# A change to a kernel

A Trainium2 kernel in raw Bass. Each change is traced through the code before it is run; then its result is given, and at the end why.

## The inputs

From the reference program:

~~~python
D_MODEL = 1024
BATCH = 1
SEQ = 512
DEPTH = 1
DEC_BATCH = 8
DEC_SEQ = 4
PAST_LEN = 2048
PAGE_SIZE = 128
HEAD_DIM = 64
ATTN_WIDTH = D_MODEL // 2
ATTN_HEADS = ATTN_WIDTH // HEAD_DIM
SSM_WIDTH = D_MODEL - ATTN_WIDTH
SSM_GROUP_CH = 16
SSM_GROUPS = SSM_WIDTH // SSM_GROUP_CH
SSM_STATE = 64
WINDOWS = (128, 512, 2048)
DILATIONS = (1, 4, 16)
MAX_WINDOW = 2048
N_BUCKETS = 32
MAX_EXACT = 16
BUCKET_MAX_DIST = 2048
N_EXPERT_GROUPS = 4
EXPERTS_PER_GROUP = 4
EXPERT_TOP_K = 2
D_EXPERT = 512
NORM_EPS = 1e-6
DT_MIN = 1e-3
DT_MAX = 1e-1
F32 = jnp.float32
kernel_name = "hymba_dilated_s5_hmoe_step"
~~~

The reference program's inputs, by name, type and shape:

~~~text
x_prompt: float32 [1, 512, 1024]
x_sample: float32 [8, 4, 1024]
c_prompt: float32 [1, 1024]
c_sample: float32 [8, 1024]
cache_k: float32 [1, 8, 2048, 8, 64]
cache_v: float32 [1, 8, 2048, 8, 64]
state_ssm_re: float32 [1, 8, 32, 64]
state_ssm_im: float32 [1, 8, 32, 64]
rel_bias: float32 [32, 8]
ada_w: float32 [1, 1024, 6144]
ada_b: float32 [1, 6144]
norm1_g: float32 [1, 1024]
w_in: float32 [1, 1024, 2048]
ssm_a_re: float32 [1, 32, 64]
ssm_a_im: float32 [1, 32, 64]
ssm_log_dt: float32 [1, 32]
ssm_b_re: float32 [1, 32, 64, 16]
ssm_b_im: float32 [1, 32, 64, 16]
ssm_c_re: float32 [1, 32, 16, 64]
ssm_c_im: float32 [1, 32, 16, 64]
ssm_d: float32 [1, 32, 16]
glu_a: float32 [1, 32, 16, 16]
glu_b: float32 [1, 32, 16, 16]
attn_out_g: float32 [1, 512]
ssm_out_g: float32 [1, 512]
w_out: float32 [1, 1024, 1024]
norm2_g: float32 [1, 1024]
router_g_w: float32 [1, 1024, 4]
router_g_b: float32 [1, 4]
router_e_w: float32 [1, 4, 1024, 4]
router_e_b: float32 [1, 4, 4]
w_gate: float32 [1, 4, 4, 1024, 512]
w_up: float32 [1, 4, 4, 1024, 512]
w_down: float32 [1, 4, 4, 512, 1024]
final_norm_g: float32 [1024]
~~~

## The kernel

This version passes the check below. Parts that the changes do not touch are left out, as marked.

~~~python
from contextlib import ExitStack
import numpy as np
import concourse.bass as bass
from concourse import mybir
F32 = mybir.dt.float32
U32 = mybir.dt.uint32
I32 = mybir.dt.int32
ALU = mybir.AluOpType
ACT = mybir.ActivationFunctionType
AX = mybir.AxisListType
P = 128
D = 1024
KD = D // P
SEQ = 512
NSEQ, TDEC = 8, 4
NS = NSEQ * TDEC
NTOK = SEQ + NS
TW = [P] * (SEQ // P) + [NS]
NT = len(TW)
QT = SEQ // P
# ... lines 21 to 25 left out
BUCKETS, MAX_EXACT = 32, 16
GRP, GC, ST = 32, 16, 64
STT = GRP * ST // P
CH = 128
NG, EPG = 4, 4
NE = NG * EPG
FE = 512
EPS = 1e-6
EXTRA = 8
NTILE = NE + EXTRA
NEG = -1.0e30
CROWS = [r for r in range(PAST) if r >= PAST - WINDOWS[1] or r % DILATIONS[2] < TDEC]
CK = len(CROWS)
CB = CK // P
DK = CK + NS
SLOT = 4096
# ... lines 42 to 92 left out
    cols, at = {}, 0
# ... lines 94 to 97 left out
    return np.concatenate(list(blocks.values()), axis=1), cols
# ... lines 99 to 112 left out
class Order:
    def __init__(self, eng, sem, base=0):
        self.eng, self.sem, self.n = eng, sem, base
    def __call__(self, ins):
        ins.then_inc(self.sem, 1)
        self.n += 1
        self.eng.wait_ge(self.sem, self.n)
# ... lines 120 to 123 left out
def _build(nc, I, O, ctx):
    B0 = 16512
    def at(name, shape, off, dt=F32):
        assert off % 32 == 0 and B0 + off + 4 * int(np.prod(shape[1:])) <= 229368, name
        return nc.alloc_sbuf_tensor_at(name, shape, dt, offset=B0 + off)
    def sem(name):
        return ctx.enter_context(nc.semaphore(name))
    RING, E, C, SM = 0, 65536, 98304, 98304 + 6656
    HT, QK, V, U = 106496, 123904, 141312, 151552
    TAB, W = 160256, 176640
# ... lines 134 to 138 left out
    ering = [at(f"ering{i}", [P, SLOT], RING + 16384 * i) for i in range(R2)]
# ... lines 140 to 142 left out
    def cst(name, rows=P):
        a, b = CCOL[name]
        return const[0:rows, a:b]
    sm_at = [SM]
    def small(name, cols, rows=P, dt=F32):
# ... lines 148 to 157 left out
    stat = small("stat", 64)
# ... lines 159 to 198 left out
    x2 = at("x2", [P, NT, D], QK)
    mod3P = at("mod3P", [P, 3, D], QK + 20480)
    mod3S = at("mod3S", [NS, 3, D], TAB)
    xt3 = at("xt3", [P, 2, D], W)
    h2 = at("h2", [P, 2, D], W + 8192)
    pt1, pt2 = at("pt1", [P, 2, D], W + 16384), at("pt2", [P, D], W + 24576)
    rw = at("rw", [P, KD, 20], W + 28672)
    rb = at("rb", [1, 20], W + 29312)
    rt_at = [TAB + 12288]
    def rt(name, shape, dt=F32):
        n = int(np.prod(shape[1:])) * 4
        if rt_at[0] <= W < rt_at[0] + n:
            rt_at[0] = W + 29440
        t = at(name, shape, rt_at[0], dt)
        rt_at[0] += (n + 31) // 32 * 32
        return t
    lg = rt("logits", [P, NT, 20])
    g4a, g4b, g4c = [rt(n, [P, NT, 4]) for n in ("g4a", "g4b", "g4c")]
    ghot = rt("ghot", [P, NT, 4])
    gmax, gsum = rt("gmax", [P, NT]), rt("gsum", [P, NT])
    e16 = rt("e16", [P, NT, NE])
    esel, o1, o2 = [rt(n, [P, NT, 4]) for n in ("esel", "o1", "o2")]
    v1, v2, w1, w2 = [rt(n, [P, NT]) for n in ("v1", "v2", "w1", "w2")]
    E1, E2, M = [rt(n, [P, NT, NE]) for n in ("E1", "E2", "M")]
    pos = rt("pos", [P, NT, NE])
    cnt, nx, xb, nx2 = [rt(n, [P, NE]) for n in ("cnt", "nx", "xb", "nx2")]
    slot = rt("slotrow", [P, NT, NE])
    sl = [rt("slot0", [P, NT]), rt("slot1", [P, NT])]
    ms = [rt("inslot0", [P, NT]), rt("inslot1", [P, NT])]
    td = rt("tile_dist", [P, NT, NTILE])
    tt = [rt("tile_tok0", [P, NT, NTILE]), rt("tile_tok1", [P, NT, NTILE])]
    tm = rt("tile_tmp", [P, NT, NTILE])
    slot1h = at("slot1h", [P, 2, NT, P], HT + 8192)
    gidx = rt("gidx", [P, NTILE], U32)
    sidx = rt("sidx", [P, 2, NT], U32)
# ... lines 234 to 239 stand in the diff
    a_s = at("a_s", [P, 2, FE], W + 16384)
    a_t = at("a_t", [P, 2, FE], W + 20480)
# ... lines 242 to 248 stand in the diff
    g_d = nc.dram_tensor("g_d", [HEADS, 640], F32).ap()
    h2_d = nc.dram_tensor("h2_d", [NTOK, D], F32).ap()
    y_d = nc.dram_tensor("y_d", [NTILE * P, D], F32).ap()
    made = {}
    def s(name):
        if name not in made:
            made[name] = sem("s_" + name)
        return made[name]
    rfull = [sem(f"ring_full{i}") for i in range(R1)]
    efull = [sem(f"ering_full{i}") for i in range(R2)]
    s_x = [sem(f"x_full{i}") for i in range(2)]
    s_modst = [sem(f"mod_stored{i}") for i in range(2)]
    s_toep = [sem(f"toep_full{i}") for i in range(2)]
# ... lines 262 to 268 stand in the diff
        eng.wait_ge(rfull[i % R1], 16 * (i // R1 + 1))
    def used(eng, i):
        if i < IT_WIN:
            eng.wait_ge(s("ada"), i + 1)
        elif i < IT_OH:
            it = i - IT_WIN
            if it == 2:
                eng.wait_ge(s("v"), NT)
            else:
                eng.wait_ge(s("z"), 8 * (it + 1 - (it > 2)))
        elif i == IT_OH:
            eng.wait_ge(s("dbp"), 1)
        elif i < IT_WO:
# ... lines 282 to 288 stand in the diff
    @block.sync
    def _(sp):
        for dst, srcd in ((const[:, :], I["const"]), (par[:, :], I["par"]), (cT[:, :, :], I["cT"]),
                          (ctab33[:, :], I["tab33"]), (ohp[:, :], I["oh_prompt"]),
                          (ct[0][:, :, :], I["ct_re"]), (ct[1][:, :, :], I["ct_im"]),
                          (adab[:, :], I["ada_b"]),
                          (ngain[:, 0, :], I["norm1_g"].partition_broadcast(NC)),
                          (ngain[:, 1, :], I["norm2_g"].partition_broadcast(NC))):
            sp.dma_start(dst, srcd).then_inc(s("init"), 16)
        ada_v = I["ada_w"].rearrange("(k p) n -> p k n", p=P)
        win_v = I["w_in"].rearrange("(k p) n -> p k n", p=P)
        wo_v = I["w_out"].rearrange("(k p) n -> p k n", p=P)
        def item(i):
            if i >= R1:
                used(sp, i - R1)
            r = ring[i % R1]
            if i < IT_WIN:
                c = i - IT_ADA
                dst, src = r[:, :].rearrange("p (k n) -> p k n", k=KD), ada_v[:, :, 512 * c:512 * (c + 1)]
            elif i < IT_OH:
                c = i - IT_WIN
                dst, src = r[:, :].rearrange("p (k n) -> p k n", k=KD), win_v[:, :, 512 * c:512 * (c + 1)]
            elif i == IT_OH:
                dst, src = r[0:BUCKETS + 1, 0:TDEC * DK], I["oh_decode"]
            elif i < IT_WO:
                g, m = divmod(i - IT_KV, 8)
                n = 4 * g + m % 4
                dst, src = r[:, 0:4 * CK], I["cache_v" if m >= 4 else "cache_k"][n]
            else:
                c = i - IT_WO
                dst, src = r[:, :].rearrange("p (k n) -> p k n", k=KD), wo_v[:, :, 512 * c:512 * (c + 1)]
            sp.dma_start(dst, src).then_inc(rfull[i % R1], 16)
        def x_tile(j):
            if j >= 2:
                sp.wait_ge(s("h"), j - 1)
            sp.dma_start(xt[0:TW[j], j % 2, :], I["x"][tok(j), :]).then_inc(s_x[j % 2], 16)
        for i in range(8):
            item(i)
        sp.wait_ge(s("tables"), 1)
# ... lines 328 to 331 left out
        for b in range(2):
            sp.wait_ge(s_modst[b], 16 * N_ADA // 2)
        sp.wait_ge(s("btT"), 8)
        sp.dma_start(modP[:, :, :], mod_d[0:1, 0:2 * D].rearrange("a (v n) -> (a v) n", v=2)
                     .partition_broadcast(P)).then_inc(s("modld"), 16)
# ... lines 337 to 343 left out
        sp.wait_ge(s("gluo"), QT + 1)
        sp.wait_ge(s("dOp"), NSEQ)
        sp.wait_ge(s("attS"), 1)
        sp.wait_ge(s("kvst"), 48)
        sp.dma_start(mod3P[:, :, :], mod_d[0:1, 2 * D:5 * D].rearrange("a (v n) -> (a v) n", v=3)
                     .partition_broadcast(P)).then_inc(s("mod3"), 16)
        for t in range(TDEC):
            sp.dma_start(mod3S[t:NS:TDEC, :, :], mod_d[1:NC, 2 * D:5 * D].rearrange("a (v n) -> a v n", v=3))\
              .then_inc(s("mod3"), 16)
        sp.wait_ge(s("attT"), NT)
        sp.wait_ge(s("ssmst"), 48)
        sp.dma_start(rw[:, :, :], I["router_w"]).then_inc(s("mod3"), 16)
        sp.dma_start(rb[:, :], I["router_b"]).then_inc(s("mod3"), 16)
        for j in range(NT):
            if j >= 2:
                sp.wait_ge(s("x2"), j - 1)
            sp.dma_start(xt3[0:TW[j], j % 2, :], I["x"][tok(j), :]).then_inc(s_x3[j % 2], 16)
        done = (s("egate"), s("eup"), s("ey"))
        def expert(e, u):
            for w, (name, k) in enumerate((("w_gate", KD), ("w_up", KD), ("w_down", FE // P))):
                yield (w, ering[3 * u + w][:, :].rearrange("p (k n) -> p k n", k=k),
                       I[name][bass.ds(e, 1)].rearrange("a (k p) n -> p (a k) n", p=P))
        for u in range(2):
            for w, dst, src in expert(u, u):
                m = 3 * u + w
                if m < R1:
                    used(sp, N_ITEMS - R1 + (m - N_ITEMS) % R1)
                if m >= 4:
                    sp.wait_ge(s("yp"), 4 * QT + 1)
                sp.dma_start(dst, src).then_inc(efull[m], 16)
        with sp.Fori(1, NE // 2) as i:
            for u in range(2):
                for w, dst, src in expert(2 * i + u, u):
# ... lines 377 to 388 stand in the diff
            sp.wait_ge(s_fst[b], 16 * ((NT - b + 1) // 2))
    @block.gpsimd
    def _(pool):
        o = Order(pool, s("pool_order"))
# ... lines 393 to 395 left out
        for half in range(2):
            for r in range(4):
                for b, src in enumerate((bbr, bbi)):
                    if half == 0 and r == 0 and b == 0:
                        pool.wait_ge(s("bbar"), 1)
                    rows = slice(64 * half, 64 * half + 64)
                    c0 = 32 * r + GC * half
                    ins = pool.tensor_copy(bpad[b][rows, r::4, c0:c0 + GC], src[rows, r::4, :])
                    o(ins)
        pool.sem_inc(s("bpad"), 1)
        for n, c in enumerate((2, 3, 8, 9)):
# ... lines 407 to 411 left out
        for j in range(NT):
            w = TW[j]
            pool.wait_ge(s("hA"), j + 1)
            sh = modP[:, 0, :] if j < QT else modS[:, 0, :]
# ... lines 416 to 426 left out
        for h in range(HEADS):
            if h >= 2:
                pool.wait_ge(s("S"), QT * (h - 1))
            pool.dma_start(toep[:, h % 2, :], bass.AP(g_d.tensor, 640 * h, [[1, P], [1, SEQ]]))\
                .then_inc(s_toep[h % 2], 16)
        pool.wait_ge(s("pt"), HEADS * QT)
# ... lines 433 to 438 stand in the diff
            o(pool.tensor_copy(qbd[r, :, h // 2, TDEC * h:TDEC * (h + 1)],
                               qkT[r, h // 2, SEQ:NTOK].rearrange("p (n t) -> p n t", t=TDEC)))
        pool.sem_inc(s("qbd"), 1)
# ... lines 442 to 451 left out
        for i in range(16):
# ... lines 453 to 460 left out
            if k == QT - 1:
# ... lines 462 to 475 left out
        pool.dma_start(h0v(gr), I["h0_re"]).then_inc(s("h0"), 16)
        pool.dma_start(h0v(gi), I["h0_im"]).then_inc(s("h0"), 16)
# ... lines 478 to 502 left out
        for j in range(NT):
            w = TW[j]
            m3 = mod3P if j < QT else mod3S
            pool.wait_ge(s("wog"), j + 1)
            pool.wait_ge(s_x3[j % 2], 16 * (j // 2 + 1))
            o(pool.tensor_tensor(pt2[0:w, :], pt1[0:w, j % 2, :], m3[0:w, 0, :], ALU.mult))
            pool.tensor_tensor(x2[0:w, j, :], pt2[0:w, :], xt3[0:w, j % 2, :], ALU.add).then_inc(s("x2"), 1)
            pool.wait_ge(s("hA"), NT + j + 1)
            pool.tensor_tensor(h2[0:w, j % 2, :], h2[0:w, j % 2, :], m3[0:w, 1, :], ALU.add).then_inc(s("h"), 1)
            pool.wait_ge(s("h"), NT + j + 1)
            pool.dma_start(h2_d[tok(j), :], h2[0:w, j % 2, :]).then_inc(s_h2st[j % 2], 16)
# ... lines 514 to 536 stand in the diff
        def f(out, in_, func, **kw):
            return nc.scalar.activation(out, in_, func, **kw)
        act.wait_ge(s("init"), 160)
        f(cE[:, :, :], cT[:, :, :], ACT.Exp, scale=-1.0).then_inc(s("cexp"), 1)
# ... lines 541 to 545 left out
        f(pr[:, 6, :], pr[:, 4, :], ACT.Sin, scale=0.5).then_inc(s("sin"), 1)
        for c in range(N_ADA):
# ... lines 548 to 551 left out
            f(modsb[:, c % 2, :], ps[0:NC, c % 2, :], ACT.Copy, bias=1.0 if scale_row else 0.0)\
# ... lines 553 to 558 left out
            if c == 3:
                for n in range(8):
                    act.wait_ge(s("btT"), n + 1)
                    b, q = n // 4, n % 4
                    f(bt[b][:, 4 * q:4 * q + 4, :], ps[:, 2 + n % 2, :].rearrange("p (a b) -> p a b", a=4), ACT.Copy)\
# ... lines 564 to 566 left out
        for j in range(NT):
            w = TW[j]
            act.wait_ge(s_x[j % 2], 16 * (j // 2 + 1))
            f(ps[0:w, 6:8, :], xt[0:w, j % 2, :].rearrange("p (a b) -> p a b", a=2), ACT.Square,
              accum_out=stat[0:w, j:j + 1]).then_inc(s("sq"), 1)
            act.wait_ge(s("rin"), j + 1)
            f(stat[0:w, 16 + j:17 + j], stat[0:w, 8 + j:9 + j], ACT.Sqrt).then_inc(s("rt"), 1)
# ... lines 574 to 577 left out
        for z in range(12):
            kind, c = divmod(z, 4)
            act.wait_ge(s("z"), 2 * z + 1)
            dst = qkT[:, 4 * kind + c, 0:SEQ] if kind < 2 else uT[:, c, 0:SEQ]
            f(dst, ps[:, z % 2, :], ACT.Copy, scale=DH ** -0.5 if kind == 0 else 1.0).then_inc(s("za"), 1)
# ... lines 583 to 586 left out
        act.dma_start(O["v"][0:SEQ, :].rearrange("(j p) n -> p j n", p=P), vrow[:, 0:QT, :]).then_inc(s("kvst"), 16)
        act.dma_start(O["v"][SEQ:NTOK, :], vrow[0:NS, QT, :]).then_inc(s("kvst"), 16)
        for st in range(HEADS * QT):
# ... lines 590 to 595 left out
            f(Sb[:, st % 2, 0:m], ps[:, st % 2, 0:m], ACT.Exp, bias=stat[:, 26 + st % 2:27 + st % 2],
              accum_out=stat[:, 28 + st % 2:29 + st % 2]).then_inc(s("P"), 1)
# ... lines 598 to 600 left out
            f(PTs[:, st % 2, 0:m], ps[:, 2 + st % 2, 0:m], ACT.Copy).then_inc(s("ptr"), 1)
        def att_norm(j):
            w = TW[j]
            f(ps[0:w, 0, :], att[0:w, j, :], ACT.Square, accum_out=stat[0:w, j:j + 1]).then_inc(s("sq"), 1)
            act.wait_ge(s("rin"), NT + j + 1)
            f(stat[0:w, 16 + j:17 + j], stat[0:w, 8 + j:9 + j], ACT.Sqrt).then_inc(s("rt"), 1)
        act.wait_ge(s("att"), HEADS * QT)
        for j in range(QT):
            att_norm(j)
        def gelu(n, w):
# ... lines 611 to 613 left out
            f(th[:, :, 0:w], y2[:, :, 0:w], ACT.Tanh, scale=float(np.sqrt(2.0 / np.pi))).then_inc(s("gth"), 1)
            act.wait_ge(s("glut"), n + 1)
            f(th[:, :, 0:w], ps[:, 6, 0:4 * w].rearrange("p (a b) -> p a b", a=4), ACT.Tanh, scale=0.25)\
                .then_inc(s("gate"), 1)
        def dec_exp(g):
# ... lines 619 to 623 left out
            f(dPT[:, 4:7, :], ps[:, 3, 0:3 * P].rearrange("p (a b) -> p a b", a=3), ACT.Copy)
            f(dPT[0:NS, 7, :], ps[0:NS, 3, 3 * P:4 * P], ACT.Copy).then_inc(s("dPta"), 1)
# ... lines 626 to 631 left out
        gelu(4, NS)
        act.wait_ge(s("attS"), 1)
        att_norm(QT)
        act.wait_ge(s("ssin"), 1)
# ... lines 636 to 642 stand in the diff
            act.wait_ge(s("x2"), j + 1)
            if j >= 2:
                act.wait_ge(s("hTp"), 2 * (NT + j - 1))
                act.wait_ge(s_h2st[j % 2], 16 * (j // 2))
            f(h2[0:w, j % 2, :], x2[0:w, j, :], ACT.Square,
              accum_out=stat[0:w, j:j + 1]).then_inc(s("sq"), 1)
            act.wait_ge(s("rin"), 2 * NT + j + 1)
            f(stat[0:w, 16 + j:17 + j], stat[0:w, 8 + j:9 + j], ACT.Sqrt).then_inc(s("rt"), 1)
            act.wait_ge(s("hTp"), 2 * (NT + j) + 1)
            f(h2T[:, 0:4, tok(j)], ps[:, 6, 0:4 * w].rearrange("p (a b) -> p a b", a=4), ACT.Copy)\
                .then_inc(s("hTa"), 1)
        act.wait_ge(s("h"), 2 * NT)
        act.wait_ge(s("x2"), NT)
        act.dma_start(mod3P[:, 1, :], mod_d[0:1, 5 * D:6 * D].partition_broadcast(P)).then_inc(s("endld"), 16)
        for t in range(TDEC):
            act.dma_start(mod3S[t:NS:TDEC, 0, :], mod_d[1:NC, 5 * D:6 * D]).then_inc(s("endld"), 16)
        act.dma_start(fgain[:, :], I["final_g"].partition_broadcast(P)).then_inc(s("endld"), 16)
        act.wait_ge(s("gexpin"), 1)
# ... lines 661 to 674 stand in the diff
            f(ysb[:, u, 0:512], ps[:, 6, :], ACT.Copy).then_inc(s("eya"), 1)
# ... lines 676 to 694 stand in the diff
              accum_out=stat[0:w, j:j + 1]).then_inc(s("sq"), 1)
            act.wait_ge(s("rin"), 3 * NT + j + 1)
            f(stat[0:w, 16 + j:17 + j], stat[0:w, 8 + j:9 + j], ACT.Sqrt).then_inc(s("rt"), 1)
            act.wait_ge(s("fo"), j + 1)
            act.dma_start(O["y"][tok(j), :], fo[0:w, j % 2, :]).then_inc(s_fst[j % 2], 16)
    @block.vector
    def _(dve):
        o = Order(dve, s("dve_order"))
        v = nc.vector
        tt_, ts_, stt = v.tensor_tensor, v.tensor_scalar, v.scalar_tensor_tensor
        o(v.memset(stat[:, :], 1.0))
# ... lines 706 to 710 left out
        o(ts_(lam_re, pa("a_re"), -1e-4, None, ALU.min))
# ... lines 712 to 716 left out
        o(ts_(q_(7), q_(3), 1.0 / (2 * np.pi), big, ALU.mult, ALU.add))
        o(ts_(q_(7), q_(7), -big, None, ALU.add))
        o(stt(out=q_(4), in0=q_(7), scalar=-c1, in1=q_(3), op0=ALU.mult, op1=ALU.add))
        o(stt(out=q_(4), in0=q_(7), scalar=-(2 * np.pi - c1), in1=q_(4), op0=ALU.mult, op1=ALU.add))
        ts_(q_(4), q_(4), 3.1415925, -3.1415925, ALU.min, ALU.max).then_inc(s("phr"), 1)
        dve.wait_ge(s("cexp"), 1)
        o(ts_(cE[:, :, :], cE[:, :, :], 1.0, None, ALU.add))
# ... lines 724 to 781 left out
        def rstd(j, w, width, n):
            dve.wait_ge(s("sq"), n)
            ts_(stat[0:w, 8 + j:9 + j], stat[0:w, j:j + 1], 1.0 / width, EPS, ALU.mult, ALU.add).then_inc(s("rin"), 1)
            dve.wait_ge(s("rt"), n)
            o(v.reciprocal(stat[0:w, 56 + j:57 + j], stat[0:w, 16 + j:17 + j]))
# ... lines 787 to 800 left out
        def z_small(z):
            kind, c = divmod(z, 4)
            dve.wait_ge(s("z"), 2 * z + 2)
            dst = qkT[:, 4 * kind + c, SEQ:NTOK] if kind < 2 else uT[:, c, SEQ:NTOK]
            ts_(dst, ps[:, 6 + z % 2, 0:NS], DH ** -0.5 if kind == 0 else 1.0, None, ALU.mult).then_inc(s("zd"), 1)
# ... lines 806 to 819 left out
        def row_max(st):
# ... lines 821 to 824 left out
            ts_(stat[:, 26 + b:27 + b], stat[:, 24 + b:25 + b], -1.0, None, ALU.mult).then_inc(s("sm"), 1)
        def head_out(st):
# ... lines 827 to 829 left out
            v.reciprocal(stat[:, 30 + b:31 + b], stat[:, 28 + b:29 + b]).then_inc(s("rd"), 1)
# ... lines 831 to 839 left out
        def att_tile(j):
            w = TW[j]
            rstd(j, w, AW, NT + j + 1)
            ts_(att[0:w, j, :], att[0:w, j, :], stat[0:w, 56 + j:57 + j], None, ALU.mult).then_inc(s("attn"), 1)
# ... lines 844 to 871 left out
        def gelu_glu(n, w, t0):
            dve.wait_ge(s("yp"), 4 * n + 4 if n < QT else 4 * QT + 1)
# ... lines 874 to 883 left out
            dve.wait_ge(s("gate"), n + 1)
# ... lines 885 to 892 left out
        def dec_softmax(g):
# ... lines 894 to 902 left out
            ts_(dstat[:, 4:5], dstat[:, 2:3], -1.0, None, ALU.mult).then_inc(s("dSm"), 1)
# ... lines 904 to 910 left out
        def dec_out(g):
            dve.wait_ge(s("dOp"), 4 * (g + 1))
            stt(out=dO[:, g, :], in0=ps[:, 4, :], scalar=dstat[:, 6:7], in1=cst("headsel"),
# ... lines 914 to 931 left out
        v.tensor_copy(att[0:NS, QT, :], ps[0:NS, 4, :]).then_inc(s("attS"), 1)
        gelu_glu(QT, NS, SEQ)
        att_tile(QT)
        dve.wait_ge(s("gluo"), NT)
        ts_(dstat[:, 16:16 + NT], dstat[:, 8:8 + NT], 1.0 / (D - AW), EPS, ALU.mult, ALU.add).then_inc(s("ssin"), 1)
        dve.wait_ge(s("ssrt"), 1)
        o(v.reciprocal(rssm[:, 0:NT], dstat[:, 24:24 + NT]))
        o(v.memset(lg[:, :, :], 0.0))
        dve.wait_ge(s("mod3"), 112)
# ... lines 941 to 946 stand in the diff
        for j in range(NT):
            w = TW[j]
            m3 = mod3P if j < QT else mod3S
            join(j)
            rstd(j, w, D, 2 * NT + j + 1)
            stt(out=h2[0:w, j % 2, :], in0=x2[0:w, j, :], scalar=stat[0:w, 56 + j:57 + j], in1=m3[0:w, 2, :],
# ... lines 953 to 961 left out
        first = cst("first").unsqueeze(1).broadcast_to([P, NT, 4])
        def first_max(hot, vals, top, t1):
            o(v.tensor_reduce(top[:, :], vals, AX.X, ALU.max))
            o(tt_(t1[:, :, :], vals, b4(top), ALU.is_equal))
            o(tt_(t1[:, :, :], t1[:, :, :], first, ALU.mult))
            o(v.tensor_reduce(gmax[:, :], t1[:, :, :], AX.X, ALU.max))
# ... lines 968 to 970 left out
        o(tt_(ghot[:, :, :], ghot[:, :, :], b4(cst("valid")), ALU.mult))
# ... lines 972 to 974 left out
        o(v.tensor_reduce(esel[:, :, :], e16[:, :, :].rearrange("p j (g e) -> p j e g", g=NG), AX.X, ALU.add))
        first_max(o1, esel[:, :, :], v1, g4c)
        o(stt(out=esel[:, :, :], in0=o1[:, :, :], scalar=NEG, in1=esel[:, :, :], op0=ALU.mult, op1=ALU.add))
# ... lines 978 to 983 left out
        o(v.tensor_reduce(gsum[:, :], g4b[:, :, :], AX.X, ALU.add))
        dve.wait_ge(s("gapexp"), 1)
        o(ts_(w1[:, :], w2[:, :], 1.0, None, ALU.add))
        o(tt_(w1[:, :], w1[:, :], gsum[:, :], ALU.mult))
        o(v.reciprocal(w1[:, :], w1[:, :]))
        o(tt_(w2[:, :], w2[:, :], w1[:, :], ALU.mult))
        dve.wait_ge(s("posp"), 1)
        o(v.tensor_copy(pos[:, :, :], ps[:, 0, 0:NT * NE].rearrange("p (j e) -> p j e", j=NT)))
        o(v.tensor_copy(cnt[:, :], ps[:, 1, 0:NE]))
        o(ts_(nx[:, :], cnt[:, :], float(P), None, ALU.is_gt))
        for i in range(2, -(-NTOK // P)):
            o(stt(out=nx[:, :], in0=cnt[:, :], scalar=float(P * i), in1=nx[:, :], op0=ALU.is_gt, op1=ALU.add))
        o(v.tensor_tensor_scan(xb[:, :], cst("ones")[:, 0:NE], nx[:, :], 0.0, ALU.mult, ALU.add))
        o(tt_(xb[:, :], xb[:, :], nx[:, :], ALU.subtract))
        be = lambda a: a[:, :].unsqueeze(1).broadcast_to([P, EXTRA, NE])
        jb = cst("jidx").unsqueeze(2).broadcast_to([P, EXTRA, NE])
        o(tt_(eid8[:, :, :], be(xb), jb, ALU.subtract))
        o(tt_(eid9[:, :, :], eid8[:, :, :], be(nx), ALU.add))
        o(ts_(eid9[:, :, :], eid9[:, :, :], 0.0, None, ALU.is_gt))
# ... lines 1003 to 1009 stand in the diff
        o(tt_(slot[:, :, :], slot[:, :, :], bj(nx2), ALU.mult))
        o(tt_(slot[:, :, :], slot[:, :, :], pos[:, :, :], ALU.add))
        o(tt_(slot[:, :, :], slot[:, :, :], bj(cst("ebase")), ALU.add))
        tbb = cst("tbase").unsqueeze(1).broadcast_to([P, NT, NTILE])
        bt_ = lambda a: a[:, :].unsqueeze(2).broadcast_to([P, NT, NTILE])
        for k, E_ in enumerate((E1, E2)):
            o(tt_(e16[:, :, :], E_[:, :, :], slot[:, :, :], ALU.mult))
            o(v.tensor_reduce(sl[k][:, :], e16[:, :, :], AX.X, ALU.add))
            o(v.tensor_copy(sidx[:, k, :], sl[k][:, :]))
            o(tt_(td[:, :, :], tbb, bt_(sl[k]), ALU.subtract))
            o(ts_(tm[:, :, :], td[:, :, :], -float(P), None, ALU.is_gt))
            o(stt(out=tt[k][:, :, :], in0=td[:, :, :], scalar=0.0, in1=tm[:, :, :], op0=ALU.is_le, op1=ALU.mult))
            o(tt_(tm[:, :, :], tt[k][:, :, :], td[:, :, :], ALU.mult))
            o(v.tensor_reduce(ms[k][:, :], tm[:, :, :], AX.X, ALU.add))
            o(ts_(ms[k][:, :], ms[k][:, :], -1.0, None, ALU.mult))
            o(tt_(slot1h[:, k, :, :], cst("iota").unsqueeze(1).broadcast_to([P, NT, P]),
                  ms[k][:, :].unsqueeze(2).broadcast_to([P, NT, P]), ALU.is_equal))
            o(tt_(tt[k][:, :, :], tt[k][:, :, :], bt_(cst("tokid")), ALU.mult))
            ins = tt_(tt[k][:, :, :], tt[k][:, :, :], bt_(cst("valid")), ALU.mult)
# ... lines 1029 to 1037 stand in the diff
            dve.wait_ge(s("esilu"), t + 1)
# ... lines 1039 to 1068 stand in the diff
        mm = t_.matmul
        ident = cst("ident")
        def tr(out, in_):
            n = in_.shape[0]
            return mm(out, lhsT=in_, rhs=ident[0:n, 0:n], start=True, stop=True, is_transpose=True)
        pe.wait_ge(s("init"), 160)
        mm(ps[0:HEADS, 6, :], ctab33[:, :], ohp[:, 0:512], start=True, stop=True)
        mm(ps[0:HEADS, 7, 0:128], ctab33[:, :], ohp[:, 512:640], start=True, stop=True).then_inc(s("gp"), 1)
        pe.wait_ge(s("cs"), 1)
        for c in range(N_ADA):
# ... lines 1079 to 1081 left out
            mm(out, cst("ones", 1)[:, 0:NC], adab[:, 512 * c:512 * (c + 1)], start=True, stop=False)
            wait_item(pe, IT_ADA + c)
            r = ring[(IT_ADA + c) % R1]
            for k in range(KD):
                ins = mm(out, cS[:, k, :], r[:, 512 * k:512 * (k + 1)], start=False, stop=k == KD - 1)
# ... lines 1087 to 1114 left out
        for it in range(N_WIN):
# ... lines 1116 to 1152 left out
        def scores(st):
            h, qt = divmod(st, QT)
            rows = slice(64 * (h % 2), 64 * (h % 2) + 64)
# ... lines 1156 to 1194 left out
        pe.wait_ge(s("attTe"), QT)
# ... lines 1196 to 1198 left out
        def dec_item(m):
# ... lines 1200 to 1202 left out
            rows = slice(32 * n4, 32 * n4 + 32)
# ... lines 1204 to 1274 left out
        pe.wait_ge(s("gluo"), QT)
# ... lines 1276 to 1285 left out
        pe.wait_ge(s("yread"), QT)
        hs = [a[:, :, :].rearrange("p a b -> p (a b)") for a in (hr, hi)]
        for t in range(STT):
            r_, q = t % 4, t // 4
            for n in range(2):
                ins = mm(ps[32 * r_:32 * r_ + 32, 7, NS * q:NS * (q + 1)], ct[n][:, t, :], hs[n][:, NS * t:NS * (t + 1)],
                         start=n == 0, stop=n == 1, tile_position=(0, 32 * r_))
        ins.then_inc(s("yp"), 1)
        s5_glu(QT, NS)
        att_t(QT)
# ... lines 1296 to 1299 left out
        def h2_t(j):
            w = TW[j]
# ... lines 1302 to 1305 left out
            for half in range(2):
                for c in range(4):
                    k = 4 * half + c
                    ins = tr(ps[:, 6 + half, w * c:w * (c + 1)], h2[0:w, j % 2, P * k:P * (k + 1)])
                ins.then_inc(s("hTp"), 1)
        def logits(j):
            w = TW[j]
# ... lines 1313 to 1315 left out
            mm(out, cst("ones", 1)[:, 0:w], rb[:, :], start=True, stop=False)
            for k in range(KD):
                ins = mm(out, h2T[:, k, tok(j)], rw[:, k, :], start=False, stop=k == KD - 1)
            ins.then_inc(s("lg"), 1)
# ... lines 1320 to 1335 stand in the diff
        h2_t(NT - 1)
        logits(NT - 1)
        pe.wait_ge(s("rM"), 1)
        for j in range(NT):
            for j2 in range(j + 1):
                mm(ps[:, 0, NE * j:NE * (j + 1)], cst("tri") if j2 == j else cst("ones"), M[:, j2, :],
                   start=j2 == 0, stop=j2 == j)
        for j in range(NT):
            ins = mm(ps[:, 1, 0:NE], cst("ones"), M[:, j, :], start=j == 0, stop=j == NT - 1)
        ins.then_inc(s("posp"), 1)
        pe.wait_ge(s("oneh"), 2)
        for k in range(2):
            for j in range(NT):
                ins = mm(ps[:, 2, 0:NTILE], slot1h[:, k, j, :], tt[k][:, j, :], start=k + j == 0,
                         stop=(k, j) == (1, NT - 1))
        ins.then_inc(s("idxp"), 1)
        def rows_t(t, u, wait_gather):
            pe.wait_ge(s_xg[u], wait_gather)
# ... lines 1354 to 1383 stand in the diff
                             start=c == 0, stop=c == 3)
# ... lines 1385 to 1399 stand in the diff
    x = {k: np.asarray(v) for k, v in inputs.items()}
    nc = bacc.Bacc("TRN2", target_bir_lowering=False, num_devices=1)
    def state(a):
        return np.ascontiguousarray(a.reshape((STT, P) + a.shape[2:]).swapaxes(0, 1))
    def channel(a):
        return np.ascontiguousarray(a.reshape(4, P).T)
    def blocks(a, n):
        g, r, c = a.shape
        out = np.zeros((g // n, n, r, n, c), a.dtype)
# ... lines 1409 to 1413 left out
           state(np.broadcast_to(x["ssm_log_dt"][0][:, None], (GRP, ST))),
           channel(x["ssm_d"][0].reshape(-1)), channel(x["attn_out_g"][0]), channel(x["ssm_out_g"][0]),
           state(x["ssm_b_re"][0]).reshape(P, -1), state(x["ssm_b_im"][0]).reshape(P, -1)]
# ... lines 1417 to 1422 stand in the diff
        "tab33": np.concatenate([x["rel_bias"], np.ones((1, HEADS), np.float32)]),
        "oh_prompt": OH_PROMPT, "oh_decode": OH_DECODE,
        "ct_re": blocks(x["ssm_c_re"][0].transpose(0, 2, 1), 2).transpose(1, 0, 2),
# ... lines 1426 to 1431 left out
        "x": np.concatenate([x["x_prompt"][0], x["x_sample"].reshape(NS, D)]),
# ... lines 1433 to 1435 left out
        "router_w": np.concatenate([x["router_g_w"][0], x["router_e_w"][0].transpose(1, 0, 2).reshape(D, NE)], axis=1)
        .reshape(KD, P, NG + NE).transpose(1, 0, 2),
        "router_b": np.concatenate([x["router_g_b"][0], x["router_e_b"][0].reshape(-1)])[None, :],
        "w_gate": x["w_gate"][0].reshape(NE, D, FE), "w_up": x["w_up"][0].reshape(NE, D, FE),
        "w_down": x["w_down"][0].reshape(NE, FE, D),
    }
    A = {k: np.ascontiguousarray(a) for k, a in A.items()}
    I = {k: nc.dram_tensor("in_" + k, a.shape, mybir.dt.from_np(a.dtype), kind="ExternalInput").ap()
         for k, a in A.items()}
    shapes = {"y": (NTOK, D), "kT": (AW, NTOK), "v": (NTOK, AW), "ssm_p": (P, 2, STT), "ssm_s": (P, 2 * STT * NSEQ)}
    O = {k: nc.dram_tensor("out_" + k, shp, F32, kind="ExternalOutput").ap() for k, shp in shapes.items()}
    build(nc, I, O)
    r = run_bass_kernel_spmd(nc, [{"in_" + k: a for k, a in A.items()}], core_ids=[0]).results[0]
    y, kT, v, sp, ss = (np.asarray(r["out_" + k]) for k in ("y", "kT", "v", "ssm_p", "ssm_s"))
    k = kT.T
    heads = lambda a, lead: np.ascontiguousarray(a.reshape(lead + (HEADS, DH)))
    sp = sp.transpose(1, 2, 0).reshape(2, 1, 1, GRP, ST)
# ... lines 1453 to 1458 left out
~~~

## The check

Each version is built for the chip and then run in the instruction-level simulator with its race detector on. The run must end, and the outputs must be finite and agree with the reference within bounds. A version can fail by a data race, a semaphore race, a deadlock, NaN or inf, wrong values, a read of memory that it has not written, or a refusal by the build. The simulator fills memory that was never written with NaN and refuses most reads of bytes that still belong to an earlier tile.

## Change 1, to the kernel above

~~~diff
--- before.py
+++ after.py
@@ -234,6 +234,7 @@
     eid8, eid9 = rt("eid8", [P, EXTRA, NE]), rt("eid9", [P, EXTRA, NE])
     eid = rt("eid", [P, EXTRA])
     eidi = rt("eidi", [P, EXTRA], I32)
+    xtot, npair = rt("extra_tiles", [P, 1]), rt("extra_pairs", [P, 1], I32)
     wk = [w1, w2]
     xg = at("xg", [P, 2, D], W)
     xgT = at("xgT", [P, 2, KD, P], W + 8192)
@@ -242,7 +243,7 @@
     aT = at("aT", [P, 2, 4, P], W + 24576)
     ysb = at("ysb", [P, 2, D], HT)
     fgain = at("fgain", [P, D], QK + 20480)
-    yg = at("yg", [P, 2, 2, D], W)
+    yg = at("yg", [P, NT, 2, D], RING)
     fo = at("fo", [P, 2, D], W + 16384)
     ps = nc.alloc_psum_tensor("ps", [P, 8, 512], F32)
     mod_d = nc.dram_tensor("mod_d", [NC, 6 * D], F32).ap()
@@ -262,7 +263,6 @@
     s_x3 = [sem(f"x3_full{i}") for i in range(2)]
     s_xg = [sem(f"xg_full{i}") for i in range(2)]
     s_yst = [sem(f"y_stored{i}") for i in range(2)]
-    s_yg = [sem(f"yg_full{i}") for i in range(2)]
     s_fst = [sem(f"out_stored{i}") for i in range(2)]
     s_h2st = [sem(f"h2_stored{i}") for i in range(2)]
     def wait_item(eng, i):
@@ -282,7 +282,7 @@
             g, c = divmod(i - IT_KV, 8)
             eng.wait_ge(s("dS") if c < 4 else s("dOp"), 4 * g + c % 4 + 1)
         else:
-            eng.wait_ge(s("wo"), NT)
+            eng.wait_ge(s("woS"), NT)
     def tok(j):
         return slice(j * P, j * P + TW[j])
     block = ctx.enter_context(nc.Block())
@@ -377,12 +377,14 @@
                     sp.wait_ge(done[w], 2 * i + (u - 1))
                     sp.dma_start(dst, src).then_inc(efull[3 * u + w], 16)
         sp.wait_ge(s("eid"), 1)
+        pairs = sp.value_load(npair[0:1, 0:1], min_val=0, max_val=EXTRA // 2)
         with sp.Fori(0, EXTRA // 2) as i:
-            for u in range(2):
-                e = sp.value_load(eidi[0:1, bass.ds(2 * i + u, 1)], min_val=0, max_val=NE - 1)
-                for w, dst, src in expert(e, u):
-                    sp.wait_ge(done[w], 2 * i + (NE + u - 1))
-                    sp.dma_start(dst, src).then_inc(efull[3 * u + w], 16)
+            with sp.If(pairs > i):
+                for u in range(2):
+                    e = sp.value_load(eidi[0:1, bass.ds(2 * i + u, 1)], min_val=0, max_val=NE - 1)
+                    for w, dst, src in expert(e, u):
+                        sp.wait_ge(done[w], 2 * i + (NE + u - 1))
+                        sp.dma_start(dst, src).then_inc(efull[3 * u + w], 16)
         sp.wait_ge(s("kvst"), 48)
         sp.wait_ge(s("ssmst"), 48)
         for b in range(2):
@@ -433,6 +435,7 @@
         pool.wait_ge(s("pv"), HEADS * QT)
         pool.dma_start(glu[:, 0, :, :], I["glu_a"]).then_inc(s("glul"), 16)
         pool.dma_start(glu[:, 1, :, :], I["glu_b"]).then_inc(s("glul"), 16)
+        pool.dma_start(y_d[NE * P:NTILE * P, :], I["zero"].partition_broadcast(EXTRA * P)).then_inc(s("yzero"), 16)
         o(pool.memset(qbd[:, :, :, :], 0.0))
         for h in range(HEADS):
             r = slice(64 * (h % 2), 64 * (h % 2) + 64)
@@ -514,23 +517,35 @@
         pool.wait_ge(s_h2st[0], 48)
         pool.wait_ge(s_h2st[1], 32)
         pool.wait_ge(s("gidx"), 1)
-        for t in range(NTILE):
+        def gather(t):
             u = t % 2
             if t >= 2:
                 pool.wait_ge(s("xgp"), t - 1)
                 pool.wait_ge(s_xg[u], 16 * (t // 2))
             pool.indirect_dma_start(xg[:, u, :], None, h2_d, bass.IndirectOffsetOnAxis(ap=gidx[:, t:t + 1], axis=0))\
                 .then_inc(s_xg[u], 16)
+        for t in range(NE):
+            gather(t)
+        pool.wait_ge(s("eid"), 1)
+        pairs = pool.value_load(npair[0:1, 0:1], min_val=0, max_val=EXTRA // 2)
+        for i in range(EXTRA // 2):
+            with pool.If(pairs > i):
+                gather(NE + 2 * i)
+                gather(NE + 2 * i + 1)
         pool.wait_ge(s("y_all"), 1)
-        pool.wait_ge(s("xgp"), NTILE)
         for j in range(NT):
             w = TW[j]
             for k in range(2):
-                if j >= 2:
-                    pool.wait_ge(s("x3"), j - 1)
-                pool.indirect_dma_start(yg[0:w, j % 2, k, :], None, y_d,
+                pool.indirect_dma_start(yg[0:w, j, k, :], None, y_d,
                                         bass.IndirectOffsetOnAxis(ap=sidx[0:w, k, j:j + 1], axis=0))\
-                    .then_inc(s_yg[j % 2], 16)
+                    .then_inc(s("yg"), 16)
+        for j in range(NT):
+            w = TW[j]
+            g2 = mod3P[0:w, 1, :] if j < QT else mod3S[0:w, 0, :]
+            pool.wait_ge(s("endld"), 96)
+            pool.wait_ge(s("ysum"), j + 1)
+            a = yg[0:w, j, 0, :]
+            pool.tensor_tensor(a, a, g2, ALU.mult).then_inc(s("ygate"), 1)
     @block.scalar
     def _(act):
         o = Order(act, s("act_order"))
@@ -636,7 +651,7 @@
         f(dstat[:, 24:24 + NT], dstat[:, 16:16 + NT], ACT.Sqrt).then_inc(s("ssrt"), 1)
         for j in range(NT):
             w = TW[j]
-            act.wait_ge(s("wo"), j + 1)
+            act.wait_ge(s("woA"), j + 1)
             if j >= 2:
                 act.wait_ge(s("x2"), j - 1)
             f(pt1[0:w, j % 2, :].rearrange("p (a b) -> p a b", a=2), ps[0:w, 0:2, :], ACT.Copy).then_inc(s("woa"), 1)
@@ -661,14 +676,16 @@
         f(g4b[:, :, :], g4a[:, :, :], ACT.Exp).then_inc(s("gexp"), 1)
         act.wait_ge(s("gapin"), 1)
         f(w2[:, :], v2[:, :], ACT.Exp).then_inc(s("gapexp"), 1)
-        def tile(t, u):
+        def rows(t, u):
             act.wait_ge(s("xgp"), t + 1)
             f(xgT[:, u, 0:4, :], ps[:, 4, :].rearrange("p (a b) -> p a b", a=4), ACT.Copy).then_inc(s("xga"), 1)
+        def gate(t, u):
             act.wait_ge(s("egate"), t + 1)
             f(a_t[:, u, :], ps[:, u, :], ACT.Tanh, scale=0.5).then_inc(s("eth"), 1)
+        def hidden(t, u):
             act.wait_ge(s("aTp"), t + 1)
             f(aT[:, u, :, :], ps[:, u, :].rearrange("p (a b) -> p a b", a=4), ACT.Copy).then_inc(s("aTe"), 1)
-        def finish_tile(t, u, dst, waity):
+        def finish(t, u, dst, waity):
             act.wait_ge(s("ey"), t + 1)
             if waity is not None:
                 act.wait_ge(s_yst[u], waity)
@@ -676,19 +693,52 @@
             act.wait_ge(s("eya"), t + 1)
             act.wait_ge(s("eyd"), t + 1)
             act.dma_start(dst, ysb[:, u, :]).then_inc(s_yst[u], 16)
+        def y_tile(t):
+            return y_d.rearrange("(t p) n -> t p n", p=P)[bass.ds(t, 1)].rearrange("t p n -> (t p) n")
+        rows(0, 0)
+        gate(0, 0)
+        rows(1, 1)
+        for t in (1, 2):
+            u = t % 2
+            gate(t, u)
+            hidden(t - 1, 1 - u)
+            rows(t + 1, 1 - u)
+            finish(t - 1, 1 - u, y_d[P * (t - 1):P * t, :], None)
+        with act.Fori(1, NE // 2 - 1) as i:
+            for u in (1, 0):
+                t = 2 * i + (2 - u)
+                gate(t, u)
+                hidden(2 * i + (1 - u), 1 - u)
+                rows(2 * i + (3 - u), 1 - u)
+                finish(2 * i + (1 - u), 1 - u, y_tile(2 * i + (1 - u)), 16 * i)
+        gate(NE - 1, 1)
+        hidden(NE - 2, 0)
+        finish(NE - 2, 0, y_tile(NE - 2), 16 * (NE // 2 - 1))
+        hidden(NE - 1, 1)
+        finish(NE - 1, 1, y_tile(NE - 1), 16 * (NE // 2 - 1))
+        act.wait_ge(s("eid"), 1)
+        act.wait_ge(s("yzero"), 16)
+        pairs = act.value_load(npair[0:1, 0:1], min_val=0, max_val=EXTRA // 2)
+        with act.Fori(0, EXTRA // 2) as i:
+            with act.If(pairs > i):
+                rows(2 * i + NE, 0)
+                gate(2 * i + NE, 0)
+                rows(2 * i + (NE + 1), 1)
+                gate(2 * i + (NE + 1), 1)
+                for u in range(2):
+                    hidden(2 * i + (NE + u), u)
+                    finish(2 * i + (NE + u), u, y_tile(2 * i + (NE + u)), 16 * i + 16 * (NE // 2))
         for u in range(2):
-            tile(u, u)
-            finish_tile(u, u, y_d[P * u:P * (u + 1), :], None)
-        with act.Fori(1, NTILE // 2) as i:
-            for u in range(2):
-                tile(2 * i + u, u)
-                finish_tile(2 * i + u, u,
-                            y_d.rearrange("(t p) n -> t p n", p=P)[bass.ds(2 * i + u, 1)]
-                            .rearrange("t p n -> (t p) n"), 16 * i)
-        for u in range(2):
-            act.wait_ge(s_yst[u], 16 * NTILE // 2)
+            act.wait_ge(s_yst[u], 16 * pairs + 16 * (NE // 2))
         act.sem_inc(s("y_all"), 1)
-        for j in range(NT):
+        for n in range(NT + 2):
+            if n < NT:
+                j, w = n, TW[n]
+                act.wait_ge(s("yg"), 32 * (j + 1))
+                f(yg[0:w, j, 0, :], yg[0:w, j, 0, :], ACT.Copy, scale=w1[0:w, j:j + 1]).then_inc(s("yw"), 1)
+            if n < 2:
+                continue
+            j = n - 2
             w = TW[j]
             act.wait_ge(s("x3"), j + 1)
             f(ps[0:w, 0:2, :], x2[0:w, j, :].rearrange("p (a b) -> p a b", a=2), ACT.Square,
@@ -941,6 +991,7 @@
         def join(j):
             w = TW[j]
             dve.wait_ge(s("woa"), j + 1)
+            dve.wait_ge(s("woS"), j + 1)
             a = pt1[0:w, j % 2, :].rearrange("p (a b) -> p a b", a=2)
             stt(out=a, in0=ps[0:w, 2:4, :], scalar=rssm[0:w, j:j + 1], in1=a, op0=ALU.mult, op1=ALU.add)\
                 .then_inc(s("wog"), 1)
@@ -1003,7 +1054,11 @@
         o(stt(out=eid9[:, :, :], in0=eid8[:, :, :], scalar=0.0, in1=eid9[:, :, :], op0=ALU.is_le, op1=ALU.mult))
         o(tt_(eid9[:, :, :], eid9[:, :, :], be(cst("eidx")), ALU.mult))
         o(v.tensor_reduce(eid[:, :], eid9[:, :, :], AX.X, ALU.add))
-        v.tensor_copy(eidi[:, :], eid[:, :]).then_inc(s("eid"), 1)
+        o(v.tensor_copy(eidi[:, :], eid[:, :]))
+        o(v.tensor_reduce(xtot[:, :], nx[:, :], AX.X, ALU.add))
+        o(ts_(eid[:, 0:EXTRA // 2], cst("jidx")[:, 0:EXTRA:2], xtot[:, 0:1], None, ALU.is_lt))
+        o(v.tensor_reduce(xtot[:, :], eid[:, 0:EXTRA // 2], AX.X, ALU.add))
+        v.tensor_copy(npair[:, :], xtot[:, :]).then_inc(s("eid"), 1)
         o(stt(out=nx2[:, :], in0=xb[:, :], scalar=float(P), in1=cst("exbase"), op0=ALU.mult, op1=ALU.add))
         bj = lambda a: a[:, :].unsqueeze(1).broadcast_to([P, NT, NE])
         o(ts_(slot[:, :, :], pos[:, :, :], float(P), None, ALU.is_ge))
@@ -1029,9 +1084,10 @@
             ins.then_inc(s("oneh"), 1)
         dve.wait_ge(s("idxp"), 1)
         v.tensor_copy(gidx[:, :], ps[:, 2, 0:NTILE]).then_inc(s("gidx"), 1)
-        def tile(t, u, wait_store):
+        def rows(t, u):
             dve.wait_ge(s("xgp"), t + 1)
             v.tensor_copy(xgT[:, u, 4:8, :], ps[:, 5, :].rearrange("p (a b) -> p a b", a=4)).then_inc(s("xgd"), 1)
+        def hidden(t, u):
             dve.wait_ge(s("eth"), t + 1)
             stt(out=a_s[:, u, :], in0=a_t[:, u, :], scalar=1.0, in1=ps[:, u, :], op0=ALU.add, op1=ALU.mult)\
                 .then_inc(s("esilu"), 1)
@@ -1039,30 +1095,55 @@
             dve.wait_ge(s("eup"), t + 1)
             stt(out=a_t[:, u, :], in0=a_s[:, u, :], scalar=0.5, in1=ps[:, 2 + u, :], op0=ALU.mult, op1=ALU.mult)\
                 .then_inc(s("ahid"), 1)
+        def finish(t, u, wait_store):
             dve.wait_ge(s("ey"), t + 1)
             if wait_store is not None:
                 dve.wait_ge(s_yst[u], wait_store)
             v.tensor_copy(ysb[:, u, 512:1024], ps[:, 7, :]).then_inc(s("eyd"), 1)
-        for u in range(2):
-            tile(u, u, None)
-        with dve.Fori(1, NTILE // 2) as i:
-            for u in range(2):
-                tile(2 * i + u, u, 16 * i)
-        dve.wait_ge(s("endld"), 96)
-        for j in range(NT):
-            w = TW[j]
-            g2 = mod3P[0:w, 1, :] if j < QT else mod3S[0:w, 0, :]
-            dve.wait_ge(s_yg[j % 2], 32 * (j // 2 + 1))
-            a, b = yg[0:w, j % 2, 0, :], yg[0:w, j % 2, 1, :]
-            o(ts_(a, a, w1[0:w, j:j + 1], None, ALU.mult))
-            o(stt(out=a, in0=b, scalar=w2[0:w, j:j + 1], in1=a, op0=ALU.mult, op1=ALU.add))
-            o(tt_(a, a, g2, ALU.mult))
-            tt_(x2[0:w, j, :], x2[0:w, j, :], a, ALU.add).then_inc(s("x3"), 1)
-            rstd(j, w, D, 3 * NT + j + 1)
-            if j >= 2:
-                dve.wait_ge(s_fst[j % 2], 16 * (j // 2))
-            stt(out=fo[0:w, j % 2, :], in0=x2[0:w, j, :], scalar=stat[0:w, 56 + j:57 + j], in1=fgain[0:w, :],
-                op0=ALU.mult, op1=ALU.mult).then_inc(s("fo"), 1)
+        rows(0, 0)
+        hidden(0, 0)
+        rows(1, 1)
+        for t in (1, 2):
+            u = t % 2
+            hidden(t, u)
+            rows(t + 1, 1 - u)
+            finish(t - 1, 1 - u, None)
+        with dve.Fori(1, NE // 2 - 1) as i:
+            for u in (1, 0):
+                hidden(2 * i + (2 - u), u)
+                rows(2 * i + (3 - u), 1 - u)
+                finish(2 * i + (1 - u), 1 - u, 16 * i)
+        hidden(NE - 1, 1)
+        finish(NE - 2, 0, 16 * (NE // 2 - 1))
+        finish(NE - 1, 1, 16 * (NE // 2 - 1))
+        dve.wait_ge(s("eid"), 1)
+        pairs = dve.value_load(npair[0:1, 0:1], min_val=0, max_val=EXTRA // 2)
+        with dve.Fori(0, EXTRA // 2) as i:
+            with dve.If(pairs > i):
+                for u in range(2):
+                    rows(2 * i + (NE + u), u)
+                    if u:
+                        hidden(2 * i + NE, 0)
+                hidden(2 * i + (NE + 1), 1)
+                for u in range(2):
+                    finish(2 * i + (NE + u), u, 16 * i + 16 * (NE // 2))
+        for n in range(NT + 2):
+            if n < NT:
+                j, w = n, TW[n]
+                dve.wait_ge(s("yw"), j + 1)
+                a, b = yg[0:w, j, 0, :], yg[0:w, j, 1, :]
+                stt(out=a, in0=b, scalar=w2[0:w, j:j + 1], in1=a, op0=ALU.mult, op1=ALU.add).then_inc(s("ysum"), 1)
+            if 1 <= n <= NT:
+                j, w = n - 1, TW[n - 1]
+                dve.wait_ge(s("ygate"), j + 1)
+                tt_(x2[0:w, j, :], x2[0:w, j, :], yg[0:w, j, 0, :], ALU.add).then_inc(s("x3"), 1)
+            if n >= 2:
+                j, w = n - 2, TW[n - 2]
+                rstd(j, w, D, 3 * NT + j + 1)
+                if j >= 2:
+                    dve.wait_ge(s_fst[j % 2], 16 * (j // 2))
+                stt(out=fo[0:w, j % 2, :], in0=x2[0:w, j, :], scalar=stat[0:w, 56 + j:57 + j], in1=fgain[0:w, :],
+                    op0=ALU.mult, op1=ALU.mult).then_inc(s("fo"), 1)
     @block.tensor
     def _(pe):
         t_ = nc.tensor
@@ -1320,16 +1401,15 @@
         pe.wait_ge(s("mod3"), 112)
         for j in range(NT):
             w = TW[j]
-            if j:
-                pe.wait_ge(s("woa"), j)
-                pe.wait_ge(s("wog"), j)
-            for half in range(2):
+            for half, (left, made_) in enumerate(((s("woa"), s("woA")), (s("wog"), s("woS")))):
+                if j:
+                    pe.wait_ge(left, j)
                 for n in range(2):
                     r = ring[(IT_WO + n) % R1]
                     for k in range(4 * half, 4 * half + 4):
                         ins = mm(ps[0:w, 2 * half + n, :], mixT[:, k, tok(j)], r[:, 512 * k:512 * (k + 1)],
                                  start=k % 4 == 0, stop=k % 4 == 3)
-            ins.then_inc(s("wo"), 1)
+                ins.then_inc(made_, 1)
             if j:
                 h2_t(j - 1)
                 logits(j - 1)
@@ -1354,30 +1434,31 @@
             for c in range(KD):
                 ins = tr(ps[:, 4 + c // 4, P * (c % 4):P * (c % 4 + 1)], xg[:, u, P * c:P * (c + 1)])
             ins.then_inc(s("xgp"), 1)
-        def tile(t, u, turn, nxt, old=True):
-            pe.wait_ge(s("xga"), t + 1)
-            pe.wait_ge(s("xgd"), t + 1)
-            if old:
-                pe.wait_ge(s("aTe"), t - 1)
-            for w, bank in ((0, u), (1, 2 + u)):
-                pe.wait_ge(efull[3 * u + w], 16 * turn)
-                r = ering[3 * u + w]
-                for k in range(KD):
-                    ins = mm(ps[:, bank, :], xgT[:, u, k, :], r[:, 512 * k:512 * (k + 1)],
-                             start=k == 0, stop=k == KD - 1)
-                ins.then_inc(s("egate") if w == 0 else s("eup"), 1)
-            if nxt is not None:
-                rows_t(t + 1, 1 - u, nxt)
+        def weights(w, u, turn):
+            pe.wait_ge(efull[3 * u + w], 16 * turn)
+            return ering[3 * u + w]
+        def half_in(t, u, w, turn, old=True):
+            if w == 0:
+                pe.wait_ge(s("xga"), t + 1)
+                pe.wait_ge(s("xgd"), t + 1)
+                if old:
+                    pe.wait_ge(s("aTe"), t - 1)
+            r = weights(w, u, turn)
+            for k in range(KD):
+                ins = mm(ps[:, 2 * w + u, :], xgT[:, u, k, :], r[:, 512 * k:512 * (k + 1)],
+                         start=k == 0, stop=k == KD - 1)
+            ins.then_inc(s("egate") if w == 0 else s("eup"), 1)
+        def hidden_t(t, u):
             pe.wait_ge(s("ahid"), t + 1)
             for c in range(4):
                 ins = tr(ps[:, u, P * c:P * (c + 1)], a_t[:, u, P * c:P * (c + 1)])
             ins.then_inc(s("aTp"), 1)
+        def down(t, u, turn, old=True):
             pe.wait_ge(s("aTe"), t + 1)
             if old:
                 pe.wait_ge(s("eya"), t)
                 pe.wait_ge(s("eyd"), t)
-            pe.wait_ge(efull[3 * u + 2], 16 * turn)
-            r = ering[3 * u + 2]
+            r = weights(2, u, turn)
             for n in range(2):
                 for c in range(4):
                     ins = mm(ps[:, 6 + n, :], aT[:, u, c, :], r[:, D * c + 512 * n:D * c + 512 * (n + 1)],
@@ -1385,15 +1466,45 @@
             ins.then_inc(s("ey"), 1)
         pe.wait_ge(s("gidx"), 1)
         rows_t(0, 0, 16)
-        tile(0, 0, 1, 16, old=False)
-        pe.wait_ge(s("eya"), 1)
-        pe.wait_ge(s("eyd"), 1)
-        tile(1, 1, 1, 32, old=False)
-        with pe.Fori(1, NTILE // 2 - 1) as i:
-            tile(2 * i, 0, i + 1, 16 * i + 16)
-            tile(2 * i + 1, 1, i + 1, 16 * i + 32)
-        tile(NTILE - 2, 0, NTILE // 2, 16 * (NTILE // 2))
-        tile(NTILE - 1, 1, NTILE // 2, None)
+        half_in(0, 0, 0, 1, old=False)
+        half_in(0, 0, 1, 1)
+        rows_t(1, 1, 16)
+        for t in (1, 2):
+            u = t % 2
+            half_in(t, u, 0, 1 + t // 2, old=t >= 2)
+            hidden_t(t - 1, 1 - u)
+            half_in(t, u, 1, 1 + t // 2)
+            rows_t(t + 1, 1 - u, 32)
+            down(t - 1, 1 - u, 1, old=t >= 2)
+        with pe.Fori(1, NE // 2 - 1) as i:
+            for u in (1, 0):
+                t = 2 * i + (2 - u)
+                half_in(t, u, 0, i + (2 - u))
+                hidden_t(2 * i + (1 - u), 1 - u)
+                half_in(t, u, 1, i + (2 - u))
+                rows_t(2 * i + (3 - u), 1 - u, 16 * i + 32)
+                down(2 * i + (1 - u), 1 - u, i + 1)
+        half_in(NE - 1, 1, 0, NE // 2)
+        hidden_t(NE - 2, 0)
+        half_in(NE - 1, 1, 1, NE // 2)
+        down(NE - 2, 0, NE // 2)
+        hidden_t(NE - 1, 1)
+        down(NE - 1, 1, NE // 2)
+        pe.wait_ge(s("eid"), 1)
+        pairs = pe.value_load(npair[0:1, 0:1], min_val=0, max_val=EXTRA // 2)
+        with pe.Fori(0, EXTRA // 2) as i:
+            with pe.If(pairs > i):
+                t, turn = 2 * i + NE, i + (NE // 2 + 1)
+                rows_t(t, 0, 16 * i + 16 * (NE // 2 + 1))
+                half_in(t, 0, 0, turn)
+                half_in(t, 0, 1, turn)
+                rows_t(t + 1, 1, 16 * i + 16 * (NE // 2 + 1))
+                half_in(t + 1, 1, 0, turn)
+                hidden_t(t, 0)
+                half_in(t + 1, 1, 1, turn)
+                down(t, 0, turn)
+                hidden_t(t + 1, 1)
+                down(t + 1, 1, turn)
 def kernel(**inputs):
     import concourse.bacc as bacc
     from concourse.bass_utils import run_bass_kernel_spmd
@@ -1417,6 +1528,7 @@
     ck = x["cache_k"][0][:, CROWS]
     cv = x["cache_v"][0][:, CROWS]
     A = {
+        "zero": np.zeros(D, np.float32),
         "const": CONST,
         "par": np.concatenate(par, axis=1),
         "cT": c_all.reshape(NC, KD, P).transpose(2, 1, 0),
~~~

### Trace

1. Hunks in order.
 - New `xtot`, `npair` from `rt`. `yg` moves from W to RING as [P,NT,2,D]. `s_yg[2]` is deleted.
 - `used` waits on `woS`. SP's extra loads go under `If(pairs > i)`.
 - Pool zeroes y_d rows 2048..3071 with `yzero`, gathers extra tiles conditionally, and issues ten y gathers onto one semaphore `yg`. It then multiplies by the gate (`ysum` to `ygate`).
 - ACT waits on `woA`, has a skewed expert pipeline, a conditional extra loop, and a new final loop with `yw`.
 - DVE: `join` waits on `woS`; `npair` is computed; skewed pipeline; final loop staged over `n`.
 - PE: `wo` splits into `woA`/`woS`; banks 0-7 are driven in the skewed order. The host adds a `zero` input.

2. Space. `rt` starts at 172544. Tensors through `td` total 4064 bytes, and `tile_tok0` (480) crosses W=176640, so the rest starts at W+29440=206080. From there: tt 960, tm 480, gidx 96, sidx 64, eid8/eid9 1024, eid/eidi 64, new pair 64, which is 2752, ending at 208832. The limit is 229368-16512=212856, so it fits with 4024 bytes left.

3. `yg` in RING is 5*2*1024*4=40960 bytes, over ering slots 0, 1 and part of 2. Could a weight load or a matmul still touch them? Pool gathers after `y_all`, which ACT raises after `s_yst[u]` reaches `16 * pairs + 16 * (NE // 2)`. Those stores follow `ey` of every tile, and each weight load issued was waited on through `efull`. Extra loads are issued only for `pairs > i`, and PE consumes exactly those. The lost wait `xgp, NTILE` guarded xg at W, which yg no longer overlaps. Ordered.

4. Count of pairs. `xtot` sums `nx`; `jidx[:, 0:EXTRA:2]` is taken as 0,2,4,6 (the table is not printed), and `is_lt` counts ceil(xtot/2). `eidi` is copied under `o` before `eid` is reused, and `eid` is raised only by the last copy. Every reader of `npair` waits on `eid` first. The scalar is an fp32 [P,1] operand in SBUF, which VectorE takes.

5. y_d tail. Extra tiles that do not run keep zeros. ACT waits `s("yzero"), 16` before any extra store and before `y_all`, so both the overwrite and the gathers are ordered after the zeroing.

6. Output projection. PE half 0 of tile j waits `woa >= j` before banks 0-1, half 1 waits `wog >= j` before banks 2-3. ACT reads banks 0-1 after `woA`, DVE reads banks 2-3 after `woS`. They are different banks, so overlap with PE is allowed. Ring reuse after `woS >= NT` covers both halves.

7. PE pipeline, first trips: gate0, up0, rows1, gate1, hidden0, up1, rows2, down0, gate2, hidden1, up2, rows3, down1. ACT: rows0, gate0, rows1, gate1, hidden0, rows2, finish0. DVE: rows0, hidden0, rows1, hidden1, rows2, finish0. gate1 needs `xgd >= 2`, which DVE gives after hidden0, whose `eth` and `eup` already exist. down0 needs `aTe >= 1`, given after ACT's gate1. No cycle. SP's loads for tile 2 wait `egate>=1`, `eup>=1`, `ey>=1`, and down0 precedes any need for tile 3.

8. Middle trip i=3: u=1 gives t=7, turn 4; rows 8 on slot 0 waits 16*3+32=80, its fifth gather; down(6) turn 4. u=0 gives t=8, turn 5; rows 9 on slot 1 waits 80; down(7) turn 4. Last i=6 ends with rows 15 and down 13, then 14 and 15 follow. Stores: tile 2i waits 16*i on its own slot, matching i earlier stores; tiles 14 and 15 wait 112.

9. Buffer reuse. Bank u at gate t waits `aTe >= t-1`. Bank 2+u was read before `ahid` of t-2, which hidden_t waited on. Banks 4-5 are protected by `xga`/`xgd` in `half_in`. xgT slot reuse follows `xgp`, issued after the older up matmuls, and the Trainium skill's TensorE page says matmuls complete in program order. Banks 6-7 wait `eya`/`eyd >= t`. All hold.

10. Extra loop, i=0: rows 16 waits 144, the ninth gather; weights turn 9 is 144; SP waits `egate >= 15` and 16. PE order rows16, gate16, up16, rows17, gate17, hidden16, up17, down16, hidden17, down17. DVE does rows16, rows17, hidden16, hidden17, finish16, finish17; down17 needs `eyd >= 17`, given after hidden17, whose `eup` 18 precedes it. No cycle.

11. Final stage gathers. Pool now runs, with no wait between trips, `pool.indirect_dma_start(yg[0:w, j, k, :], ...)` and `.then_inc(s("yg"), 16)` for j=0..4, k=0..1. Ten DMAs are in flight on one semaphore. ACT waits `act.wait_ge(s("yg"), 32 * (j + 1))`. For j=0 the value 32 is meant to be DMAs (0,0) and (0,1). Can others supply it? Each DMA posts sixteen single increments from engines that finish independently. If one engine lags on (0,0) while others have finished (1,0), the sum reaches 32 with row data of j=0 missing.

12. Does anything close that? The skill's DMA page says exactly this: two DMAs in flight sharing a semaphore let an intermediate wait pass before the earlier one has landed, and it asks for one semaphore per in-flight slot. The removed code had parity semaphores `s_yg[j % 2]` plus `pool.wait_ge(s("x3"), j - 1)`, so j+2 could not be in flight while j was awaited. Both are gone, since each j has its own buffer. The retained gather keeps `pool.wait_ge(s_xg[u], 16 * (t // 2))` for the same reason. Only j=4's wait of 160 is a full total; 32, 64, 96 and 128 are ambiguous. Nothing printed closes it.

13. Remaining chain. ACT `yw` for j=0,1,2 precedes Square of 0; DVE reaches x3 of 0 at n=1 after Pool's `ygate`. `endld` moved to Pool, and DVE's fgain read is ordered through `ygate`. No deadlock.

14. Ranking. The pipeline, space and counts hold. The one fault is the shared `yg` semaphore with intermediate waits, a semaphore race whose secondary effect would be ACT reading yg rows still being written. It is structural, so a race detector should meet it at the first such wait. Some doubt remains over how strictly same-queue gathers are modelled. Forecast: a semaphore race.

Verdict before the run: it fails with a semaphore race (chance of passing: 14 in 100).

### Result

The version failed with a semaphore race.

~~~text
SemaphoreRace: Activation (I-2025) waits for semaphore $175 s_yg >= 32, which can be met by Pool (I-1321) (incremented it to 16), Pool (I-1324) (incremented it to 32) and also by Pool (I-1345) (incremented it to 144), Pool (I-1348) (incremented it to 160): on hardware the wait may pass after either.
~~~

## Trying a fix

Steps 11 and 12 found this. The wait for 32 on `s_yg` means I-1321 and I-1324, tile 0's pair by issue order; I-1345 and I-1348 reach 144 and 160, so they are tile 4's pair. A repair can give each tile its own count.

~~~diff
--- before.py
+++ after.py
@@ -264,4 +264,5 @@
     s_xg = [sem(f"xg_full{i}") for i in range(2)]
     s_yst = [sem(f"y_stored{i}") for i in range(2)]
+    s_yg = [sem(f"yg_full{i}") for i in range(NT)]
     s_fst = [sem(f"out_stored{i}") for i in range(2)]
     s_h2st = [sem(f"h2_stored{i}") for i in range(2)]
@@ -539,5 +540,5 @@
                 pool.indirect_dma_start(yg[0:w, j, k, :], None, y_d,
                                         bass.IndirectOffsetOnAxis(ap=sidx[0:w, k, j:j + 1], axis=0))\
-                    .then_inc(s("yg"), 16)
+                    .then_inc(s_yg[j], 16)
         for j in range(NT):
             w = TW[j]
@@ -735,5 +736,5 @@
             if n < NT:
                 j, w = n, TW[n]
-                act.wait_ge(s("yg"), 32 * (j + 1))
+                act.wait_ge(s_yg[j], 32)
                 f(yg[0:w, j, 0, :], yg[0:w, j, 0, :], ACT.Copy, scale=w1[0:w, j:j + 1]).then_inc(s("yw"), 1)
             if n < 2:
~~~

Each `s_yg[j]` now receives exactly two increments of 16, so the wait for 32 needs both gathers of tile j and no other DMA can meet it. All ten gathers may still be in flight. Five semaphores replace one; the message shows number 175 of 256, so room is likely. The later `yw`, `ysum`, `ygate` and `x3` chain was hidden until now, but each link has one producer and the waits close no cycle. A pass is expected. Chance of passing: 87 in 100.

The patched version passed the check.

The run confirms the repair on the simulator: each `s_yg[j]` gets two increments of 16 and the wait for 32 needs both. The `yw`, `ysum`, `ygate` and `x3` chain also passes; the patched version was not run on a chip. It cures the fault and gives up no overlap and no part of the change, since the ten gathers still issue without a wait between trips. The price is four more semaphores, and that they fit is now shown. No other place to mend shows in the printed lines.

## Why change 1 failed

The deciding rule is on the Trainium skill's page DMA: Bandwidth & Descriptors: a DMA's 16 arrives as single increments from engines that finish independently, so a later DMA can fill an earlier one's threshold. Before the change, parity semaphores and the `x3` wait kept two trips of one parity apart. A chip would be exposed too: Activation could scale `yg` rows that have not landed.

The trace in hindsight. Steps 11 and 12 decided it, and both hold. Recounted: the second `rt` region is 2752 bytes with 4024 left, rows 8 and 9 wait 80, and the first extra pair waits 144. Step 4 assumed the values of `jidx`, whose table is left out. The result settles step 14's doubt: the detector does treat these gathers, issued from one queue, as able to fill each other's count. The patched version changes only this semaphore and passes the check, which supports steps 2 to 10 and 13 there but proves nothing about a chip.

To carry over. When a change gives each DMA trip its own buffer and drops the wait that throttled issue, check that every wait on a semaphore shared by DMAs in flight asks for the full total of all increments then possible. An increment that the wait does not count must be ordered after the wait, or after the increments that the wait counts; where it is not, add that order or use separate semaphores.
